# A change to a kernel

A Trainium2 kernel in raw Bass. Each change is traced through the code before it is run; then its result is given, and at the end why.

## The inputs

From the reference program:

~~~python
D_MODEL = 1024
BATCH = 1
SEQ = 256
DEPTH = 1
MEM_LEN = 256
EPS = 1e-6
DA_HEADS = 4
DA_QK_DIM = 64
DA_V_DIM = 2 * DA_QK_DIM
DA_WIDTH = DA_HEADS * DA_V_DIM
QK_WIDTH = DA_HEADS * 2 * DA_QK_DIM
POOL_WINDOWS = (2, 4, 8, 16)
POOL_GROUPS = len(POOL_WINDOWS)
POOL_WIDTH = D_MODEL - DA_WIDTH
POOL_GROUP_DIM = POOL_WIDTH // POOL_GROUPS
MIX_WIDTH = DA_WIDTH + POOL_WIDTH
IN_WIDTH = 2 * QK_WIDTH + DA_WIDTH + POOL_WIDTH
ROPE_THETA = 500000.0
ROPE_DIM = DA_QK_DIM // 4
BLOCK_Q = 128
X_HEADS = 4
X_HEAD_DIM = D_MODEL // X_HEADS
D_FF = -(-(8 * D_MODEL) // (3 * 256)) * 256
DEPTH_2 = 2
CHUNK = 64
N_MEM = 256
HEAD_DIM = 64
MIX_WIDTH_2 = (D_MODEL * 3) // 4
N_MIX_HEADS = MIX_WIDTH_2 // HEAD_DIM
MEM_WIDTH = D_MODEL - MIX_WIDTH_2
N_MEM_HEADS = MEM_WIDTH // HEAD_DIM
D_FF_2 = 2816
DECAY_LORA = 64
AAA_LORA = 64
GATE_LORA = 128
Q_BLOCK = 128
N_MIXERS = 2
N_RWKV = (DEPTH_2 + 1) // 2
N_SB = DEPTH_2 // 2
ALPHA = (2 * DEPTH_2) ** 0.25
LN_EPS = 1e-5
def setup_inputs(seed=0):
    out = dict(first_inputs(seed))
    for name, value in second_inputs(seed + 1).items():
        if name != "x":
            out[name + "_2"] = value
    return out
def setup_inputs(seed=0):
    import zlib
    import numpy as np
    out = dict(_drawn_inputs(seed))
    spreads = {}
    factors = {'lambda_k1': 3.031,
     'lambda_q2': 3.196,
     'g_subln': 4.406,
     'g_mix_post': 3.342,
     'g_x_pre': 3.855,
     'g_mem': 2.754,
     'g_x_post': 4.129,
     'g_ffn_pre': 3.661,
     'g_ffn_post': 5.366,
     'rwkv_w_up_2': 8.0,
     'rwkv_k_k_2': 2.899,
     'rwkv_lnx_g_2': 8.0,
     'rwkv_lnx_b_2': 8.0}
    for name, (base, spread) in spreads.items():
        noise = np.random.default_rng([zlib.crc32(name.encode()), seed]).standard_normal(out[name].shape)
        drawn = base * np.exp(spread * noise) if base else spread * noise
        out[name] = __import__('jax').numpy.asarray(drawn.astype(out[name].dtype))
    for name, factor in factors.items():
        out[name] = (out[name] * factor).astype(out[name].dtype)
    return out
~~~

## The kernel

This version passes the check below. Parts that the changes do not touch are left out, as marked.

~~~python
import math
from contextlib import ExitStack
import numpy as np
import concourse.bass as bass
from concourse import mybir
F32 = mybir.dt.float32
F32R = mybir.dt.float32r
I32 = mybir.dt.int32
ALU = mybir.AluOpType
ACT = mybir.ActivationFunctionType
AX = mybir.AxisListType
P = 128
T = 256
D = 1024
FF = 2816
NF = FF // P
# ... lines 17 to 28 left out
UW = 1024
TOP = 229312
K_ID, K_AM, K_SU, K_IU, K_M1, K_SL, K_LV = 0, 128, 512, 640, 768, 896, 1024
K_ONE, K_SEL2, K_FREQ, K_BO, K_SELH = 1408, 1536, 1538, 1546, 1674
NCST = K_SELH + C7
# ... lines 34 to 41 left out
NV = sum(n for _, n in VROWS)
# ... lines 43 to 49 left out
    def new(self, *names):
        self.n += 1
        for name in names:
            assert self.value.setdefault(name, self.n) == self.n, name
        return self.sem
    def by(self, *name):
        return (self.sem, self.value[name]) if self.written else (self.sem, 1)
class Dry:
    def then_inc(self, sem, n):
        return self
# ... lines 60 to 95 left out
def build_program(nc, I, cst_in, band_in, out):
    es = ExitStack()
    with es:
        sem = lambda n: es.enter_context(nc.semaphore(n))
        sb = lambda n, s, d=F32: es.enter_context(nc.sbuf_tensor(n, s, d))
        pe_done, act_done, dve_done, pool_done = (Steps(sem(n)) for n in ("pe_done", "act_done", "dve_done", "pool_done"))
# ... lines 102 to 108 left out
        ps = [es.enter_context(nc.psum_tensor(f"ps{i}", [P, 512], F32)) for i in range(8)]
# ... lines 110 to 120 left out
        cst = sb("cst", [P, NCST])
# ... lines 122 to 139 left out
        xn, v_sb, u_sb, band, wpool, lam_in, rope, pT, _ = lay(
            inner, ("xn", [P, 2, D]), ("v_sb", [P, 2, 512]), ("u_sb", [P, 2, 512]), ("band", [P, 8 * T]),
            ("wpool", [P, 4, P]), ("lam_in", [P, 4, 64]), ("rope", [P, 16 * 16]), ("aT", [P, 4, 3, P]))
        xn2, pbx, pTx, m2, _ = lay(inner, ("xn2", [P, 2, D]), ("pbx", [P, 4, 2, T]), ("pTx", [P, 2, 2, T]),
# ... lines 144 to 146 left out
        for f in range(5):
            hb, hh, hl, _ = lay(above if f < 2 else base, (f"fhb{f}", [P, 2, 2, 512]), (f"fhh{f}", [P, NF, T], F32R),
# ... lines 149 to 151 left out
        for f, k in SPARE.items():
            eh, el, _ = lay(TOP - 8 * UW * k, (f"{f}eh", [P, k, UW], F32R), (f"{f}el", [P, k, UW], F32R))
# ... lines 154 to 160 left out
        gc, _ = lay(at3, ("rgc", [P, 3840]))
# ... lines 162 to 169 left out
        XI = ga[:, 0:3072].rearrange("p (m t) -> p m t", t=P)
        XIg = lambda g: XI[:, 4 * g:4 * g + 4, :]
        AP = gc[:, 768:3840].rearrange("p (m t) -> p m t", t=P)
        strip = [slice(32 * i, 32 * i + 32) for i in range(4)]
        by_row, by_tile, inverse = junk[:, :], gb[:, 0, :], gb[:, 1, :]
        inverse_by_row, product = by_tile, junk
        def in_halves(a, at_, rows_, cols_):
            return bass.AP(a.tensor, a.offset + at_, [list(a.ap[0]), [16 * 32 + 16, 2], list(rows_), list(cols_)])
        places = (gb[:, 1, :], junk, gb[:, 0, :])
        TI = [a[:, 0:512].rearrange("p (m t) -> p m t", t=P) for a in places]
        Qm = [a[:, 512:768].rearrange("p (m t) -> p m t", t=64) for a in places]
# ... lines 181 to 193 left out
        byh, byl, qT, kT, smq, smo, vt, m3, m3n, sa, sw, spb, spT, _ = lay(
# ... lines 195 to 197 left out
        ident = cst[:, K_ID:K_ID + P]
        C = lambda k, n, p=P: cst[0:p, k:k + n]
        M_ = lambda k, n=P: C(k, n).bitcast(I32)
        hf = [slice(k * T, k * T + T) for k in range(2)]
        hs = [slice(nh * 512, nh * 512 + 512) for nh in range(2)]
        rows = [slice(rb * P, rb * P + P) for rb in range(2)]
# ... lines 204 to 207 left out
            vplace[name] = r0
            r0 += n
        V = lambda name, i=0, n=1: vcol[:, vplace[name] + i:vplace[name] + i + n]
        VB = lambda name: V(name, 0, 6).unsqueeze(2).to_broadcast([P, 6, T])
        R = lambda k: rope[:, 16 * k:16 * k + 16]
        R3 = lambda k: R(k).rearrange("p (b f) -> p b f", b=2)
        nlam = st[:, 66:67]
        plan = weight_units(I)
        NU = len(plan)
        UNITS = {}
        for i, (key, *_) in enumerate(plan):
            UNITS.setdefault(key, []).append(i)
        last_of = lambda layer: UNITS[layer if layer in ("wo0", "wo1") else layer + "d", 0]
        spare_at = {last_of(f)[n - k]: (f, n) for f, k in SPARE.items() for n in range(k)}
        slot_of, former, holds, n_ring = [], [], {}, 0
        for i in range(NU):
            slot_of.append(spare_at.get(i, n_ring % NH))
            n_ring += i not in spare_at
            former.append(holds.get(slot_of[i]))
            holds[slot_of[i]] = i
        def after(name, n0, j=-1):
            turn_of = lambda i: i - NH if i in spare_at else former[i]
            return next((i for i in range(NH, NU) if turn_of(i) > UNITS[name, n0][j]), NU)
        after_first = lambda layer: after(layer if layer in ("wo0", "wo1") else layer + "d", 0, -tail_of(layer))
        def slot(tiles, i):
            if i in spare_at:
                f, n = spare_at[i]
                return spare[f][tiles][:, n, :]
            return (wh, wl)[tiles][:, slot_of[i], :]
        def unit(i):
            _, _, nk, n = plan[i]
            return nk, n, *(slot(t, i).rearrange("p (k n) -> p k n", k=nk) for t in range(2))
        GAINS = [I["g_mix_pre"], I["g_mem"], I["g_mix_post"], I["g_x_pre"], I["g_x_post"], I["g_ffn_pre"], I["g_ffn_post"]]
        for i, j in ((0, 0), (0, 1), (0, 2), (1, 0), (1, 1), (1, 2)):
            GAINS += [I["ln_g_2"][i, j], I["ln_b_2"][i, j]]
        gain_at = lambda n: gb[:, n % 2, :]
        gain_by = lambda n: (gain_in[n % 2], 16 * (n // 2 + n % 2)) if n else (first_gain_in, 16)
        NORMS = {"f1": (7, 0.5, "rw"), "wo0": (9, 1.0, "g2"), "f2": (11, 0.5, "g3"), "f3": (13, 0.5, "sb"),
                 "wo1": (15, 1.0, "g4"), "f4": (17, 0.5, None)}
        TURNS = {"in": (xn, xh, xl, ((2, 3), (4, 5))), "mem": (xn, mh, ml, ((4, 5), (6, 7))),
                 "q": (xn2, xh, xl, ((4, 5), (6, 7))), "m2": (m2, mh, ml, ((0, 1), (6, 7))),
                 "g0": (xn2, xh, xl, ((4, 5), (6, 7)))}
        for name in ("g1", "rw", "g2", "g3", "sb", "g4"):
            TURNS[name] = (x, xh, xl, ((4, 5), (6, 7)))
        TO_FFN = ["g0", "g1", "g2", "g3", "g4"]
        wide_of = lambda c: min(512, FF - 512 * c) // T
        fmem = lambda f: ffn_tiles[f][0][:, :, :, :].rearrange("p s b n -> p (s b n)").rearrange("p (b n) -> p b n", b=2)
        wide_q = lambda h, tb: [(xqT[:, 2 * h + j, rows[tb]], kxT[:, 2 * h + j, :]) for j in range(2)]
        half_q = lambda mq: (lambda h, tb: [(mq[64 * (h % 2):64 * (h % 2) + 64, h // 2, rows[tb]],
                                             mk2[64 * (h % 2):64 * (h % 2) + 64, h // 2, :])])
        wide_v = lambda h: [lambda mb, j=j: vx[:, mb, (2 * h + j) * P:(2 * h + j + 1) * P] for j in range(2)]
        half_v = lambda h: [lambda mb: mv2[:, mb, (h // 2) * P:(h // 2) * P + P]]
        MEMS = {"x": (256 ** -0.5, wide_q, wide_v, pbx, pTx, (4, 5), (4, 5), (2, 3)),
                "r": (0.125, half_q(mqT), half_v, rpb, rpT, (6, 7, 4, 5), (6, 7), (6, 7)),
                "s": (0.125, half_q(smq), half_v, spb, spT, (6, 7), (0, 1), (0, 1))}
        mem_st = lambda h, k: st[:, 128 + 8 * h + k:130 + 8 * h + k]
        KEYS = (slice(0, P), slice(P, 3 * P))
        pbuf = qk[:, 0:2, :].rearrange("p b d -> p (b d)")[:, 0:1536].rearrange("p (s m k) -> p s m k", s=2, m=2)
        sc8 = 64 ** -0.5
        da_banks = lambda h: (4, 5) if h % 2 == 0 else (6, 7)
        da_st = lambda h, k, i, m=0, n=2: st[:, 72 + 16 * (h % 2) + 4 * k + 2 * i + m:72 + 16 * (h % 2) + 4 * k + 2 * i + m + n]
        pooled_T = xn[:, :, :].rearrange("p b d -> p (b d)")[:, 0:1024].rearrange("p (g t) -> p g t", g=4)
        bandv = band[:, :].rearrange("p (s g t) -> p s g t", s=2, g=4)
        dan = u_sb
        H = lambda h, ck: (slice(64 * (h % 2), 64 * (h % 2) + 64), h // 2, rows[ck])
        cut_ = lambda a, bl, w: a.rearrange("p (n two b) -> p n two b", two=2, b=bl)[:, :, w, :]
        NB = (4, 2)
        heads = lambda q: range(8 * q, 8 * q + 2 * NB[q])
        hcol = lambda h: slice(64 * (h % 8), 64 * (h % 8) + 64)
        wide = lambda a, q: a[:, 512 * q:512 * q + P * NB[q]]
        hd = lambda a: a.rearrange("p (h d) -> p h d", d=64)
        z_slot = {j: k % 3 for k, j in enumerate((18, 6, 8, 10, 0, 2, 4, 12, 14, 16))}
        z_before = {10: 18, 0: 6, 2: 8, 4: 10, 12: 0, 14: 2, 16: 4}
        z_tile = lambda j: {0: Rr, 1: Kk, 2: Vv, 3: DD}[j // 6][:, j % 6:j % 6 + 2, :]
        z_by = lambda j: dve_done.by("zt", j)
        omu = st[:, 200:220]
        twelve = lambda a: a.rearrange("p c (n t) -> p (c n) t", t=P)
        RW_OF = {n0 // P + 2 * q: n0 for n0, n in RW for q in range(n // T)}
# ... lines 286 to 291 stand in the diff
                sp.dma_start(raw[:, i % NR, :].rearrange("p (k n) -> p k n", k=nk), src).then_inc(raw_in[i % NR], 16)
            x_rows = I["x"][0].rearrange("(b p) d -> p b d", p=P)
            sp.dma_start(x[:, 0, :], x_rows[:, 0, :]).then_inc(x_in[0], 16)
            sp.dma_start(gain_at(0), GAINS[0].partition_broadcast(P)).then_inc(first_gain_in, 16)
            sp.dma_start(cst[:, 0:P], cst_in[:, 0:P]).then_inc(id_in, 16)
            load(0)
            sp.dma_start(x[:, 1, :], x_rows[:, 1, :]).then_inc(x_in[1], 16)
            for i in range(1, NR):
                load(i)
            for i in range(NR, NU):
                sp.wait_ge(*dve_done.by("lo", i - NR))
                load(i)
            for rb in range(2):
                sp.wait_ge(*dve_done.by("norm", "f4", rb, 1))
                sp.dma_start(out[0, rows[rb], :], x[:, rb, :]).then_inc(x_out, 16)
            sp.wait_ge(x_out, 32)
        def pool_program(pool):
            def gain(n, *free):
                if free:
                    pool.wait_ge(*free)
                pool.dma_start(gain_at(n), GAINS[n].partition_broadcast(P)).then_inc(gain_in[n % 2], 16)
            def power(key, var, rs):
                pool.wait_ge(*dve_done.by("ms", *key))
                pool.tensor_tensor(rs, var, mhalf[:, 0:var.free_size()], ALU.pow).then_inc(pool_done.new(("rs", *key)), 1)
            def row_power(key, rb):
                power((key, rb), st[:, rb:rb + 1], st[:, 2 + rb:3 + rb])
            def sum_power(key, rb):
                power((key, rb), st[:, 12 + rb:13 + rb], st[:, 14 + rb:15 + rb])
            def var_power(key, rb):
                power((key, rb), st[:, 17 + 2 * rb:18 + 2 * rb], st[:, 20 + rb:21 + rb])
            pool.memset(mhalf[:, :], -0.5).then_inc(pool_done.new(("half",)), 1)
            pool.wait_ge(*pool_done.by("half"))
            row_power("in", 0)
            row_power("in", 1)
            pool.dma_start(cst[:, P:NCST], cst_in[:, P:NCST]).then_inc(tab_in, 16)
            pool.dma_start(vx[:, :, :], I["mem"][0].rearrange("(b p) d -> p b d", p=P)).then_inc(mem_in, 16)
            gain(1)
            for name, n in VROWS:
                src = I[name]
                if len(src.shape) == 3:
                    src = src.rearrange("a h d -> (a h d)")
                elif len(src.shape) == 2:
                    src = src.rearrange("a d -> (a d)")
                pool.dma_start(vrow[vplace[name]:vplace[name] + n, :], src.rearrange("(r p) -> r p", p=P)).then_inc(vec_in, 16)
            for j, name in enumerate(("lambda_q1", "lambda_q2", "lambda_k1", "lambda_k2")):
                pool.dma_start(lam_in[:, j, :], I[name].partition_broadcast(P)).then_inc(lam_sem, 16)
            pool.dma_start(pos_i[:, :], I["positions"].rearrange("a (b p) -> p (a b)", p=P),
                           allow_slow_non_contiguous=True).then_inc(pos_in, 16)
            row_power("mem", 0)
            row_power("mem", 1)
            pool.dma_start(band[:, :], band_in).then_inc(band_sem, 16)
            pool.dma_start(wpool[:, :, :], I["w_pool"].rearrange("g c d -> c g d")).then_inc(wpool_in, 16)
            for i in range(2):
                power(("dan", i), st[:, 104 + 4 * i:108 + 4 * i], st[:, 112 + 4 * i:116 + 4 * i])
            gain(2, *dve_done.by("xn", "in", 1))
            gain(3, *dve_done.by("xn", "mem", 1))
            sum_power("mix", 0)
            sum_power("mix", 1)
            row_power("q", 0)
            row_power("q", 1)
            pool.wait_ge(*pe_done.by("dn", "mix", 1))
            pool.dma_start(m2[:, :, :], I["mem_2"][0].rearrange("(b p) d -> p b d", p=P)).then_inc(mem_in, 16)
            gain(4, *dve_done.by("scaled", "mix", 1))
            gain(5, *dve_done.by("xn", "q", 1))
            sum_power("xo", 0)
            row_power("g0", 0)
            sum_power("xo", 1)
            row_power("g0", 1)
            gain(6, *dve_done.by("scaled", "xo", 1))
            sum_power("f0", 0)
            sum_power("f0", 1)
            gain(7, *dve_done.by("xn", "g0", 1))
            gain(8, *dve_done.by("scaled", "f0", 1))
            var_power("f1", 0)
            var_power("f1", 1)
            pool.wait_ge(*dve_done.by("T", "rw", 1, 1))
            pool.dma_start(wab[0:64, :], I["rwkv_w_up_2"][0]).then_inc(lora_in, 16)
            pool.dma_start(wab[64:128, :], I["rwkv_a_up_2"][0]).then_inc(lora_in, 16)
# ... lines 370 to 375 left out
            pool.memset(XI, 0.0).then_inc(pool_done.new(("xi0",)), 1)
# ... lines 377 to 405 left out
            for o, k in ((0, K_SU), (P, K_ONE), (2 * P, K_SU)):
                pool.tensor_copy(m3[:, o:o + P], C(k, P)).then_inc(pool_done.new(("m3", o)), 1)
# ... lines 408 to 435 left out
        def act_program(act):
# ... lines 437 to 452 left out
            def turn(name, rb):
                _, hi, _, banks = TURNS[name]
# ... lines 455 to 476 left out
            def one(key, h):
                scale, _, _, pb, _, banks, *_ = MEMS[key]
# ... lines 479 to 482 left out
            def turned_p(key, h):
                _, _, _, _, pT_, _, banks, _ = MEMS[key]
                act.wait_ge(*pe_done.by("pT", key, h))
                copy(pT_[:, h % 2, :, :], pair(banks[h % len(banks)]), "pT", key, h)
            def two(key, h):
# ... lines 488 to 491 left out
                else:
                    o = slice(64 * (h % 2), 64 * (h % 2) + 64)
                    copy((mo if key == "r" else smo)[o, h // 2, :], ps[bank][o, 0:T], "two", key, h)
            def ffn(f, last):
                hb, hh, _ = ffn_tiles[f]
# ... lines 497 to 649 left out
            square_sum("xo", 0)
            more()
            act.wait_ge(*dve_done.by("added", "xo", 0, 1))
            square_row("g0", 0, x[:, 0, :], "sq", "xo", 0, 1)
            more()
            act.wait_ge(*act_done.by("sq", "g0", 0))
            square_sum("xo", 1)
# ... lines 657 to 659 left out
            act.wait_ge(*dve_done.by("added", "xo", 1, 1))
            square_row("g0", 1, x[:, 1, :], "sq", "xo", 1, 1)
# ... lines 662 to 698 left out
            def rows_of(g):
                act.wait_ge(*dve_done.by("gram", g, 1))
                for i in range(4):
                    copy(by_row[strip[i], 256 * g:256 * g + 256].rearrange("p (m t) -> p m t", t=32),
                         AP[strip[i], 8 * g:8 * g + 8, strip[i]], "by_row", g, i)
# ... lines 704 to 756 left out
            for i in range(4):
                copy(*inverse_in(0, i), "xi", 0, i)
# ... lines 759 to 771 left out
            for q in range(2):
                turned("v_t1", q, 2 + q, NB[q], Vtm[:, 1, :])
            for i in range(NI + 2):
                if i < NI:
                    act.wait_ge(*pe_done.by("xt", i))
                    if i == 2:
                        act.wait_ge(*dve_done.by("xi", 1, 3))
                    copy(TI[i % 3], four(i % 2), "ti", i)
# ... lines 780 to 855 left out
            def O(c):
                act.wait_ge(*pe_done.by("O", c))
                for k in range(2):
                    o = slice(64 * k, 64 * k + 64)
# ... lines 860 to 940 left out
        def dve_program(dve):
# ... lines 942 to 950 left out
            def tt(o, a, b, op, *label):
                dve.tensor_tensor(o, a, b, op).then_inc(dve_done.new(label), 1)
# ... lines 953 to 960 left out
            def turn_half(name, rb, g):
                _, hi, lo, banks = TURNS[name]
# ... lines 963 to 990 left out
            def ln_add(name):
# ... lines 992 to 1003 left out
                def centre(rb):
                    dve.wait_ge(*dve_done.by("mean", name, rb))
                    dve.wait_ge(*gain_by(n))
                    for nh, s in enumerate(hs):
# ... lines 1008 to 1012 left out
                def norm(rb):
                    dve.wait_ge(*pool_done.by("rs", name, rb))
                    dve.wait_ge(*gain_by(n + 1))
                    for nh, s in enumerate(hs):
# ... lines 1017 to 1038 left out
            def ffn(f, last):
# ... lines 1040 to 1046 left out
                for c in range(1, 6):
# ... lines 1048 to 1053 left out
                    for q in range(wide_of(c)):
                        h, kt = hb[:, c % 2, q, :], slice(4 * c + 2 * q, 4 * c + 2 * q + 2)
# ... lines 1056 to 1061 left out
            def one(key, h):
                scale_, _, _, pb, _, banks, *_ = MEMS[key]
# ... lines 1064 to 1103 left out
            tt(R3(0), st[:, 68:70].unsqueeze(2).to_broadcast([P, 2, 8]), C(K_FREQ, 8).unsqueeze(1).to_broadcast([P, 2, 8]),
# ... lines 1105 to 1111 left out
            for k, c in enumerate((c1, c2, 2 * math.pi - c1 - c2)):
# ... lines 1113 to 1127 left out
            for rb in range(2):
                v = qk[:, rb, :].rearrange("p (h d) -> p h d", d=64)
                t1, t2 = v[:, :, 0:8], v[:, :, 8:16]
                cs, sn = (z[:, rb, :].unsqueeze(1).to_broadcast([P, 16, 8]) for z in (R3(2), R3(3)))
# ... lines 1132 to 1143 left out
            def maxima(h):
                s = h % 2
                for m in range(2):
                    dve.wait_ge(*pe_done.by("sc", h, m))
                    tt(pbuf[:, s, m, :], ps[da_banks(h)[m]][:, 0:384], C(K_AM, 384), ALU.add, "masked", h, m)
# ... lines 1149 to 1153 left out
            def weights(h):
# ... lines 1155 to 1159 left out
                tt(o2, o2, nlam.to_broadcast([P, 2]), ALU.mult, "sc_lam", h)
# ... lines 1161 to 1186 left out
            for i in range(2):
# ... lines 1188 to 1193 left out
                tt(dan[:, i, :].rearrange("p (h d) -> p h d", h=4), ps[4 + i][:, :].rearrange("p (h d) -> p h d", h=4),
                   st[:, 112 + 4 * i:116 + 4 * i].unsqueeze(2).to_broadcast([P, 4, P]), ALU.mult, "dan", i)
# ... lines 1196 to 1235 left out
            sum_mean("xo", 0)
            scale("xo", 0, 4, tmp)
            add("xo", 0, tmp)
# ... lines 1239 to 1241 left out
            sum_mean("xo", 1)
            scale("xo", 1, 4, tmp)
            turn("g0", 0)
            add("xo", 1, tmp)
# ... lines 1246 to 1265 left out
                tt(dst, dst, zs[:, z_slot[j], :, 0:T - 1], ALU.add, "zt", j)
            def scan(q):
                for k in range(2):
                    c = 2 * q + k
                    dve.wait_ge(*act_done.by("ld", c))
                    for n in range(2):
                        dve.tensor_tensor_scan(w1[:, c, rows[n]], C(K_ONE, P), LD[:, c, rows[n]], 0.0, ALU.mult,
                                               ALU.add).then_inc(dve_done.new(("scan" if n else "scan0", c)), 1)
            def unit_k(q):
                two_, b = slice(2 * q, 2 * q + 2), (4, 6, 7)[q]
                dve.wait_ge(*pe_done.by("unit", q))
                tt(KK[:, two_, :], KK[:, two_, :], pair(b), ALU.mult, "uk", q)
                tt(AA[:, two_, :], AA[:, two_, :], pair(b), ALU.mult, "u", q)
            lo_to(after("rw", 2304))
            z_in(18)
            lo_to(after("rw", 768, 2))
            scan(0)
            lo_to(after("rw", 768, 3))
            scan(1)
            z_in(6)
            z_in(8)
            lo_to(after("rw", 1280, 0))
            scan(2)
            L4 = w1.rearrange("p c (n t) -> p c n t", t=P)
            dve.wait_ge(*dve_done.by("scan", 5))
            tt(decay[:, :, 1:P + 1], twelve(w1), twelve(w1)[:, :, 63:64].to_broadcast([P, 12, P]), ALU.subtract, "lr")
            tt(zsc[:, :], L4[:, :, 0, P - 1], L4[:, :, 0, 63], ALU.subtract, "zsc0")
            dve.wait_ge(*dve_done.by("zsc0"))
            tt(zsc[:, :], zsc[:, :], L4[:, :, 1, 63], ALU.add, "zsc")
            lo_to(after("rw", 1280, 1))
            z_in(10)
            dve.wait_ge(*dve_done.by("zt", 10))
            tt(KK[:, :, :], Kk[:, :, :], VB("rwkv_k_k_2"), ALU.mult, "kk")
            lo_to(after("rw", 0, 0))
            dve.wait_ge(*act_done.by("a", 5))
            stt(BV[:, :, :], AA[:, :, :], -1.0, VB("rwkv_k_a_2"), ALU.add, ALU.mult, "ka")
            dve.wait_ge(*dve_done.by("kk"))
            stt(AA[:, :, :], KK[:, :, :], -1.0, AA[:, :, :], ALU.mult, ALU.mult, "nb")
            dve.wait_ge(*pe_done.by("norms"))
            ts(i24[:, :], ps[4][:, 0:24], 1e-24, None, ALU.max, ALU.bypass, "n2max")
            dve.wait_ge(*dve_done.by("n2max"))
            dve.reciprocal(i24[:, :], i24[:, :]).then_inc(dve_done.new(("n2",)), 1)
            lo_to(after("rw", 0, 1))
            dve.wait_ge(*act_done.by("e1"))
            tt(twelve(KK), twelve(KK), decay[:, :, 0:P], ALU.mult, "kp")
            dve.wait_ge(*dve_done.by("nb"))
            tt(AA[:, :, :], AA[:, :, :], w1, ALU.mult, "b")
            lo_to(after("rw", 0, 3))
            stt(Kk[:, :, :], BV[:, :, :], 1.0, Kk[:, :, :], ALU.add, ALU.mult, "k1")
            dve.wait_ge(*dve_done.by("b"))
            unit_k(0)
            unit_k(1)
            unit_k(2)
            lo_to(after("rw", 512, 0))
            z_in(0)
            z_in(2)
            def gram_a(g):
                for par in range(2):
                    dve.wait_ge(*pe_done.by("gram", g, par))
                    tt(AP[:, 8 * g + par:8 * g + 8:2, :], four((4, 6, 4)[g] + par),
                       C(K_SL, P).unsqueeze(1).to_broadcast([P, 4, P]), ALU.mult, "gram", g, par)
            def substitute(j):
                n, m = 15 - j, j + 1
                of = product[:, 0:2 * n * m].rearrange("p (s i c) -> p s i c", s=2, c=m)
                below = in_halves(inverse, 32 * m, [32, n], [1, m])
                if j:
                    dve.wait_ge(*dve_done.by("inverse", j - 1))
                tt(of, in_halves(by_tile, 33 * j + 1, [1, n], [0, m]), in_halves(inverse, 32 * j, [0, n], [1, m]),
                   ALU.mult, "product", j)
                dve.wait_ge(*dve_done.by("product", j))
                tt(below, below, of, ALU.add, "inverse", j)
            def one_x(h):
                _, _, _, _, _, banks, *_ = MEMS["r"]
                dve.wait_ge(*pe_done.by("one", "r", h))
                reduce(mem_st(h, 0), pair(banks[h]), ALU.max, "mx", "r", h)
                dve.wait_ge(*dve_done.by("mx", "r", h))
                ts(mem_st(h, 2), mem_st(h, 0), -0.125, None, ALU.mult, ALU.bypass, "nm", "r", h)
# ... lines 1343 to 1356 stand in the diff
                dve.wait_ge(*(pool_done.by("bm1", g) if ck else pool_done.by("mr0")))
                dve.copy_predicated(of(BM[ck], par), M_(K_SU, 2 * P).unsqueeze(1).to_broadcast([P, 2, 2 * P]),
                                    pair(b0)).then_inc(dve_done.new(("bm", ck, g, par)), 1)
                dve.wait_ge(*pe_done.by("gb", ck, g, par))
                dve.copy_predicated(of(MR[ck], 1 - par), M_(K_IU).unsqueeze(1).to_broadcast([P, 2, P]),
                                    ps[b0 + 1][:, 0:T].rearrange("p (k t) -> p k t", k=2)).then_inc(dve_done.new(("mr", ck, g, par)), 1)
            def z_of(q):
                dve.wait_ge(*pe_done.by("zst", q))
                for k in range(NB[q]):
                    c = 4 * q + k
                    stt(Z0[:, c, :], ps[4 + q][:, k * P:k * P + P], zsc[:, c:c + 1], C(K_BO, P), ALU.mult, ALU.mult, "z0s", c)
            gram_a(0)
            gram_a(1)
            lo_to(after("rw", 512, 1))
            z_in(4)
            gram_a(2)
            lo_to(after("rw", 1536, 0))
            dve.wait_ge(*pool_done.by("unit"))
            for g in range(3):
                for i in range(4):
                    dve.wait_ge(*act_done.by("by_row", g, i))
            dve.transpose(by_tile, by_row.rearrange("p (m j) -> p j m", j=32)).then_inc(dve_done.new(("by_tile",)), 1)
            dve.wait_ge(*dve_done.by("by_tile"))
            for j in range(3):
                substitute(j)
            lo_to(after("rw", 1536, 1))
            for j in range(3, 15):
                substitute(j)
            dve.wait_ge(*dve_done.by("inverse", 14))
            dve.transpose(inverse_by_row.rearrange("p (m i) -> p i m", i=32), inverse).then_inc(dve_done.new(("inverse_by_row",)), 1)
            dve.wait_ge(*dve_done.by("inverse_by_row"))
            dve.wait_ge(*pool_done.by("xi0"))
            for i in range(4):
                dve.tensor_copy(*inverse_in(1, i)).then_inc(dve_done.new(("xi", 1, i)), 1)
            z_in(12)
            z_in(14)
            z_in(16)
            one_x(0)
            one_x(1)
            for i in range(NI + 2):
                if i < NI:
                    if i == 2:
                        dve.wait_ge(*act_done.by("xi", 0, 3))
                    inv_a(i)
                if i >= 2:
                    inv_b(i - 2)
                if i < 2:
                    one_x(i + 2)
                if i < 4:
                    shares("r", i)
                elif i == 4:
                    dve.wait_ge(*dve_done.by("k1"))
                    dve.wait_ge(*act_done.by("rk", 5))
                    tt(BV[:, :, :], BV[:, :, :], Kk[:, :, :], ALU.mult, "bonus")
                elif i == 5:
                    dve.wait_ge(*dve_done.by("bonus"))
                    tt(Kk[:, :, :], Kk[:, :, :], w1, ALU.mult, "kh")
                elif i == 6:
                    tt(twelve(Rr), twelve(Rr), decay[:, :, 1:P + 1], ALU.mult, "r")
                elif i < 13:
                    lo_to(min(after("rw", 2560), split[0] + 1))
                for name, *to in FILL.get(i, ()):
                    if name == "bv":
                        q, = to
                        two_ = slice(2 * q, 2 * q + 2)
                        dve.wait_ge(*pe_done.by("bo", q))
                        tt(BV[:, two_, :], Vv[:, two_, :], pair(6 + q % 2), ALU.mult, "bv", q)
                    elif name == "gram_b":
                        gram_b(0, *to, 6)
            dve.wait_ge(*act_done.by("ze"))
            gram_b(1, 0, 0, 0)
            gram_b(1, 0, 1, 2)
            z_of(0)
            gram_b(1, 1, 0, 0)
            z_of(1)
            gram_b(1, 1, 1, 2)
            gram_b(1, 2, 0, 6)
# ... lines 1434 to 1437 left out
            for ck in range(2):
                S = lambda k, q: st[:, 144 + 12 * k + 8 * q:144 + 12 * k + 8 * q + 2 * NB[q]]
                each = lambda a, q: a.unsqueeze(2).to_broadcast([P, 2 * NB[q], 64])
# ... lines 1441 to 1458 left out
            for q in range(3):
                two_ = slice(2 * q, 2 * q + 2)
# ... lines 1461 to 1487 left out
            def O(c):
                for k in range(2):
                    o = slice(64 * k, 64 * k + 64)
# ... lines 1491 to 1549 left out
        def pe_program(pe):
            def mm(o, l, r, start, stop):
                return pe.matmul(o, l, r, start=start, stop=stop, skip_group_check=True)
# ... lines 1553 to 1585 left out
            def w_chunk(name, n0, hi, lo, banks, turned=None):
                kt = 0
                for j, i in enumerate(UNITS[name, n0]):
                    nk, n, h, l = unit(i)
                    pe.wait_ge(*dve_done.by("lo", i))
                    for k in range(nk):
                        if turned and kt % 4 == 0:
                            pe.wait_ge(*dve_done.by("T", turned, 1, kt // 4))
                        for c in range(n // P):
                            o, s = ps[banks[c // 2]][:, hf[c % 2]], slice(c * P, c * P + P)
# ... lines 1596 to 1602 left out
            def through(chunk_):
                for _ in chunk_:
                    pass
            def down(name, layer, hi, lo, order):
                units, tail = UNITS[name, 0], tail_of(layer)
                def part(n, rb):
                    _, _, h, l = unit(units[n])
# ... lines 1610 to 1614 left out
                for n, i in enumerate(units):
# ... lines 1616 to 1629 left out
            def turn_half(name, rb, g):
                src, _, _, banks = TURNS[name]
# ... lines 1632 to 1652 left out
            def one(key, h):
                _, pairs, _, _, _, banks, *_ = MEMS[key]
                for tb in range(2):
                    ab = pairs(h, tb)
                    for j, (l, r) in enumerate(ab):
                        last = mm(pair(banks[h % len(banks)])[:, tb, :], l, r, j == 0, j == len(ab) - 1)
                last.then_inc(pe_done.new(("one", key, h)), 1)
            def ones(key, h0):
                _, pairs, _, _, _, banks, *_ = MEMS[key]
# ... lines 1662 to 1667 left out
            def turned_p(key, h):
                _, _, _, pb, _, _, banks, _ = MEMS[key]
# ... lines 1670 to 1675 left out
            def two(key, h):
                _, _, tiles, _, pT_, _, _, banks = MEMS[key]
                pe.wait_ge(*act_done.by("pT", key, h))
                for j, tile in enumerate(tiles(h)):
# ... lines 1680 to 1713 left out
            for j in x_chunk("w_in", 512, xh, xl, (2, 3)):
                if j == 1:
                    pe.wait_ge(vec_in, 16 * len(VROWS))
                    pe.transpose(ps[6][:, 0:NV], vrow[0:NV, :], cst[0:NV, 0:NV]).then_inc(pe_done.new(("vrow",)), 1)
# ... lines 1718 to 1733 left out
            def scores(h):
                for i in range(2):
                    for m in range(2):
                        d = slice(64 * m, 64 * m + 64)
# ... lines 1738 to 1842 left out
            for n in down("w_xo", "xo", *of_x, range(8)):
# ... lines 1844 to 1854 left out
            pe.wait_ge(*dve_done.by("xn", "g0", 0))
            turn("g0", 0)
            def turn_g0(name, layer, rb):
                pe.wait_ge(*dve_done.by("xn", name, rb))
                turn(name, rb)
            pe.wait_ge(*act_done.by("mk2"))
            ffn(0, "g0", turn_g0, None)
            turn_added("g1", "f0", 0)
            ffn(1, "g1", turn_added, "f0")
            for j in range(2):
                x_half("mkv", 256, j, 0, mh, ml, (2, 3))
                x_half("mkv", 256, j, 1, mh, ml, (2, 3))
            turn_normed("rw", "f1", 1)
            def f_wa(q):
                for k in range(2):
                    s_ = slice((2 * q + k) * P, (2 * q + k + 1) * P)
                    w = mm(ps[4 + q % 2][:, hf[k]], wab[0:64, s_], DD[0:64, 0, :], True, True)
                    a = mm(ps[6 + q % 2][:, hf[k]], wab[64:128, s_], DD[64:128, 0, :], True, True)
                    if k:
                        w.then_inc(pe_done.new(("fw", q)), 1)
                        a.then_inc(pe_done.new(("fa", q)), 1)
            def f_unit(q):
                for k in range(2):
                    last = mm(ps[(4, 6, 7)[q]][:, hf[k]], C(K_SELH + (2 * q + k) * P, P, 12), iT[:, :], True, True)
                last.then_inc(pe_done.new(("unit", q)), 1)
            through(w_chunk("rw", 2304, xh, xl, (0,), "rw"))
            pe.wait_ge(*act_done.by("mv2", 1))
            for j in w_chunk("rw", 768, xh, xl, (2, 3)):
                if j == 2:
                    pe.wait_ge(lora_in, 48)
                    pe.wait_ge(*act_done.by("dw"))
                    f_wa(0)
                elif j == 3:
                    f_wa(1)
            pe.wait_ge(*act_done.by("z", 18))
            for j in w_chunk("rw", 1280, xh, xl, (0,)):
                if j == 0:
                    pe.wait_ge(*act_done.by("a", 1))
                    f_wa(2)
            def gram_a(g):
                for n in range(4):
                    for par in range(2):
                        ck, h = divmod(8 * g + 2 * n + par, 12)
                        last = mm(four((4, 6, 4)[g] + par)[:, n, :], KK[H(h, ck)], AA[H(h, ck)], True, True)
                        if n == 3:
                            last.then_inc(pe_done.new(("gram", g, par)), 1)
            pe.wait_ge(*act_done.by("z", 8))
            for j in w_chunk("rw", 0, xh, xl, (2, 3)):
                if j == 2:
                    pe.wait_ge(*act_done.by("kk2"))
                    for tb in range(2):
                        for c in range(6):
                            last = mm(ps[4][:, 12 * tb + 2 * c:12 * tb + 2 * c + 2], LD[:, c, rows[tb]], C(K_SEL2, 2), True, True)
                    last.then_inc(pe_done.new(("norms",)), 1)
            pe.wait_ge(*act_done.by("z", 10))
            pe.wait_ge(*act_done.by("i24"))
            for tb in range(2):
                last = pe.transpose(ps[5][0:12, rows[tb]], i24[:, 12 * tb:12 * tb + 12], ident)
            last.then_inc(pe_done.new(("iT",)), 1)
            for j in w_chunk("rw", 512, xh, xl, (0,)):
                if j == 0:
                    pe.wait_ge(*act_done.by("iT"))
                    f_unit(0)
                    f_unit(1)
                    f_unit(2)
            pe.wait_ge(*dve_done.by("kp"))
            pe.wait_ge(*dve_done.by("u", 1))
            gram_a(0)
            pe.wait_ge(*dve_done.by("u", 2))
            gram_a(1)
            pe.wait_ge(*act_done.by("z", 2))
            for j in w_chunk("rw", 1536, xh, xl, (2, 3)):
                if j == 0:
                    pe.wait_ge(*dve_done.by("gram", 0, 1))
                    gram_a(2)
            pe.wait_ge(*act_done.by("z", 4))
            through(w_chunk("rw", 2048, xh, xl, (0,)))
            pe.wait_ge(*act_done.by("z", 12))
# ... lines 1933 to 1955 stand in the diff
                    last = pe.transpose(ps[bank][:, k * P:k * P + P], src[:, 4 * q + k, rows[tb]], ident)
                last.then_inc(pe_done.new((name, q)), 1)
            def gram_b(ck, g, par, b0):
                for k in range(2):
                    a, b = H(4 * g + 2 * k + par, ck), H(4 * g + 2 * k + 1 - par, ck)
                    mm(ps[b0][:, 2 * k * P:2 * k * P + P], Kk[a], KK[a], True, True)
                    other = mm(ps[b0 + 1][:, k * P:k * P + P], AA[b], Rr[b], True, True)
                    last = mm(ps[b0][:, 2 * k * P + P:2 * k * P + 2 * P], Kk[a], Rr[a], True, True)
                other.then_inc(pe_done.new(("gb", ck, g, par)), 1)
                last.then_inc(pe_done.new(("ga", ck, g, par)), 1)
            def state_of(b, q, k, side):
                c = 4 * q + k
                mm(ps[b][:, k * P:k * P + P], side[:, c, P:2 * P], Z0[:, c, :], True, False)
            def u_of(ck, q):
                for h in heads(q):
                    last = mm(ps[(2 if ck else 6) + q][:, hcol(h)], XI[:, 12 * ck + h, :], Xs[:, 64 * h:64 * h + 64], True, True)
                last.then_inc(pe_done.new(("u", ck, q)), 1)
            def z_of(q):
                for k in range(NB[q]):
                    s_ = slice((4 * q + k) * P, (4 * q + k + 1) * P)
                    mm(ps[4 + q][:, k * P:k * P + P], khT[:, s_], Vtm[:, 0, s_], True, False)
                    last = mm(ps[4 + q][:, k * P:k * P + P], nbT[:, s_], Us[0][:, s_], False, True)
                last.then_inc(pe_done.new(("zst", q)), 1)
            def o_of(ck, q, b):
                for h in heads(q):
                    if ck and h % 2 == 0:
                        state_of(b, q, h // 2 - 4 * q, Rr)
                    mm(ps[b][:, hcol(h)], BM[ck][:, h, P:2 * P], Vtm[:, ck, 64 * h:64 * h + 64], ck == 0, False)
                    last = mm(ps[b][:, hcol(h)], MR[ck][:, h, :], Us[ck][:, 64 * h:64 * h + 64], False, True)
                last.then_inc(pe_done.new(("o", ck, q)), 1)
            def gate_of(q):
                for k in range(2):
                    c = 2 * q + k
                    last = mm(ps[(2, 3, 2)[q]][:, hf[k]], gup[:, c * P:c * P + P], DD[:, 1, :], True, True)
                last.then_inc(pe_done.new(("gate", q)), 1)
            pe.wait_ge(*dve_done.by("gram", 2, 1))
            pe.wait_ge(*dve_done.by("zt", 16))
            for q in range(2):
                tiles_turned("v_t0", Vv, 0, q, q)
            pe.wait_ge(*act_done.by("mqT"))
            ones("r", 0)
            ones("r", 2)
            pe.wait_ge(*act_done.by("z", 14))
            for q in range(2):
                tiles_turned("v_t1", Vv, 1, q, 2 + q)
            for i in range(NI + 2):
                if i < NI:
                    inv_a(i)
                if i >= 2:
                    inv_b(i - 2)
                for name, *to in FILL.get(i, ()):
                    if name == "two":
                        two("r", *to)
                    elif name == "pT":
                        h, = to
                        if h >= 2:
                            pe.wait_ge(*act_done.by("two", "r", h - 2))
                        turned_p("r", h)
                    elif name == "nb_t":
                        q, = to
                        pe.wait_ge(*act_done.by("two", "r", 2 + q))
                        tiles_turned("nb_t", AA, 0, q, 6 + q)
                    elif name == "kh_t":
                        q, = to
                        pe.wait_ge(*act_done.by("nb_t", q))
                        pe.wait_ge(*dve_done.by("kh"))
                        tiles_turned("kh_t", Kk, 0, q, 6 + q)
                    elif name == "bv":
                        q, = to
                        if q < 2:
                            pe.wait_ge(*act_done.by("kh_t", q))
                        else:
                            pe.wait_ge(*dve_done.by("bv", 0))
                        pe.wait_ge(*dve_done.by("bonus"))
                        mm(ps[6 + q % 2][:, :], C(K_BO, P), BV[:, 2 * q:2 * q + 2, :], True, True).then_inc(pe_done.new(("bo", q)), 1)
                    elif name == "gram_b":
                        g, par = to
# ... lines 2033 to 2044 left out
                if i >= NI:
                    pe.wait_ge(*act_done.by("x", 0, 1))
                    pe.wait_ge(*dve_done.by("xi", NI - 4))
# ... lines 2048 to 2050 left out
            pe.wait_ge(*dve_done.by("qm", NI - 1))
            gram_b(1, 0, 1, 2)
            pe.wait_ge(*dve_done.by("xi", NI - 2))
# ... lines 2054 to 2057 left out
            pe.wait_ge(*dve_done.by("xi", NI - 1))
# ... lines 2059 to 2110 left out
            def S(c):
# ... lines 2112 to 2115 left out
                for k in range(2):
                    o = slice(64 * k, 64 * k + 64)
                    mm(ps[4 + k][:, 0:T], kT[o, c, 0:P], qT[o, c, :], True, True)
                for k in range(2):
                    o = slice(64 * k, 64 * k + 64)
                    mm(ps[4 + k][:, T:384], kT[o, c, P:T], qT[o, c, P:T], True, True).then_inc(pe_done.new(("S", 2 * c + k)), 1)
            def L(h):
                b, s = ps[6 + h % 2 if h < FIRST else 2], sa[:, h % NS, :]
                tri, ones = C(K_SL, P), C(K_ONE, P)
# ... lines 2125 to 2228 left out
def constants():
# ... lines 2230 to 2237 left out
    for lv in range(6):
        b = 2 << lv
        odd = (np.arange(64) // b) * 2 * b + b + np.arange(64) % b
        row = np.arange(P)[:, None]
        c[:, K_LV + 64 * lv:K_LV + 64 * lv + 64] = (row // (2 * b) == odd[None, :] // (2 * b)) & (row // b % 2 == 0)
# ... lines 2243 to 2280 left out
~~~

## The check

Each version is built for the chip and then run in the instruction-level simulator with its race detector on. The run must end, and the outputs must be finite and agree with the reference within bounds. A version can fail by a data race, a semaphore race, a deadlock, NaN or inf, wrong values, a read of memory that it has not written, or a refusal by the build. The simulator fills memory that was never written with NaN and refuses most reads of bytes that still belong to an earlier tile.

## Change 1, to the kernel above

~~~diff
--- before.py
+++ after.py
@@ -286,6 +286,11 @@
         inverse_in = lambda ck, i: (XI[strip[i], 12 * ck:12 * ck + 12, strip[i]],
                                     inverse_by_row[strip[i], :].rearrange("p (m i) -> p m i", i=32)[:, 12 * ck:12 * ck + 12, :])
         level = lambda i: (3 + i // 6, i % 6)
+        halves = [slice(64 * r, 64 * r + 64) for r in range(2)]
+        odd_of = lambda g, r, bl: XI[halves[r], 4 * g:4 * g + 4, halves[r]].rearrange(
+            "p m (n two b) -> p m n two b", two=2, b=bl)[:, :, :, 1, :]
+        even = halves[0]
+        at_step = lambda i: slice(256 * (i % 2), 256 * (i % 2) + 128)
         def sync_program(sp):
             def load(i):
                 _, src, nk, _ = plan[i]
@@ -1343,14 +1348,26 @@
             def inv_a(i):
                 lv, g = level(i)
                 dve.wait_ge(*pe_done.by("q", i))
-                tt(Qm[i % 3], ps[2 + i % 2][:, 0:256].rearrange("p (k t) -> p k t", k=4),
-                   C(K_LV + 64 * lv, 64).unsqueeze(1).to_broadcast([P, 4, 64]), ALU.mult, "qm", i)
+                if lv == 5:
+                    dve.tensor_copy(Qm[i % 3][even, :, :], ps[2 + i % 2][even, 0:256].rearrange("p (k t) -> p k t", k=4)).then_inc(
+                        dve_done.new(("qm", i)), 1)
+                else:
+                    for r, half in enumerate(halves):
+                        tt(Qm[i % 3][half, :, 0:32], ps[2 + r][half, at_step(i)].rearrange("p (k t) -> p k t", k=4),
+                           cst[half, K_LV + 64 * lv + 32 * r:K_LV + 64 * lv + 32 * r + 32].unsqueeze(1).to_broadcast([64, 4, 32]),
+                           ALU.mult, *(("qm", i) if r else ("qm_low", i)))
             def inv_b(i):
                 lv, g = level(i)
                 bl = 2 << lv
-                xo = cut_(XIg(g).rearrange("p m t -> p (m t)"), bl, 1)
                 dve.wait_ge(*pe_done.by("inv", i))
-                tt(xo, xo, ps[4 + i % 2][:, 0:256].rearrange("p (n b) -> p n b", b=bl), ALU.add, "xi", i)
+                if lv == 5:
+                    dve.tensor_copy(XI[even, 4 * g:4 * g + 4, 64:128],
+                                    ps[4 + i % 2][even, 0:256].rearrange("p (k t) -> p k t", k=4)).then_inc(dve_done.new(("xi", i)), 1)
+                else:
+                    for r, half in enumerate(halves):
+                        xo = odd_of(g, r, bl)
+                        tt(xo, xo, ps[4 + r][half, at_step(i)].rearrange("p (k n b) -> p k n b", k=4, b=bl), ALU.add,
+                           *(("xi", i) if r else ("xi_low", i)))
             def gram_b(ck, g, par, b0):
                 of = lambda a, p: a[:, 4 * g + p:4 * g + p + 3:2, :]
                 dve.wait_ge(*pe_done.by("ga", ck, g, par))
@@ -1933,23 +1950,34 @@
             through(w_chunk("rw", 2560, xh, xl, (2,)))
             def inv_a(i):
                 lv, g = level(i)
-                bT, bQ = ps[i % 2], ps[2 + i % 2]
+                bT = ps[i % 2]
                 pe.wait_ge(*(act_done.by("ti", i - 2) if i >= 2 else act_done.by("v_t0", i)))
                 pe.wait_ge(*(dve_done.by("xi", i - 6) if i >= 6 else (dve_done if i >= 3 else act_done).by("xi", i // 3, 3)))
                 for k in range(4):
                     last = pe.transpose(bT[:, k * P:k * P + P], XI[:, 4 * g + k, :], ident)
                 last.then_inc(pe_done.new(("xt", i)), 1)
-                pe.wait_ge(*(dve_done.by("qm", i - 2) if i >= 2 else act_done.by("v_t1", i)))
+                pe.wait_ge(*(dve_done.by("qm", i - 2) if i >= 2 else act_done.by("v_t1", 1)))
                 for k in range(4):
-                    last = mm(bQ[:, 64 * k:64 * k + 64], AP[:, 4 * g + k, :], cut_(XI[:, 4 * g + k, :], 2 << lv, 1), True, True)
+                    if lv == 5:
+                        last = mm(ps[2 + i % 2][even, 64 * k:64 * k + 64], AP[64:128, 4 * g + k, even], XI[64:128, 4 * g + k, 64:128],
+                                  True, True)
+                    else:
+                        for r, half in enumerate(halves):
+                            last = mm(ps[2 + r][half, at_step(i)][:, 32 * k:32 * k + 32], AP[half, 4 * g + k, half],
+                                      cut_(XI[half, 4 * g + k, half], 2 << lv, 1), True, True)
                 last.then_inc(pe_done.new(("q", i)), 1)
             def inv_b(i):
-                b = ps[4 + i % 2]
-                pe.wait_ge(*(dve_done.by("xi", i - 2) if i >= 2 else act_done.by("e", "r", 2 + i, 1)))
+                lv, _ = level(i)
+                pe.wait_ge(*(dve_done.by("xi", i - 2) if i >= 2 else act_done.by("e", "r", 3, 1)))
                 pe.wait_ge(*act_done.by("ti", i))
                 pe.wait_ge(*dve_done.by("qm", i))
                 for k in range(4):
-                    last = mm(b[:, 64 * k:64 * k + 64], TI[i % 3][:, k, :], Qm[i % 3][:, k, :], True, True)
+                    if lv == 5:
+                        last = mm(ps[4 + i % 2][even, 64 * k:64 * k + 64], TI[i % 3][even, k, even], Qm[i % 3][even, k, :], True, True)
+                    else:
+                        for r, half in enumerate(halves):
+                            last = mm(ps[4 + r][half, at_step(i)][:, 32 * k:32 * k + 32], TI[i % 3][half, k, half],
+                                      Qm[i % 3][half, k, 0:32], True, True)
                 last.then_inc(pe_done.new(("inv", i)), 1)
             def tiles_turned(name, src, tb, q, bank):
                 for k in range(NB[q]):
~~~

### Trace

1. Hunks in order.
 - Helpers: `halves` (partitions 0–63, 64–127), `odd_of`, `even`, `at_step(i)` = columns 0:128 or 256:384.
 - DVE `inv_a`: reads banks 2 and 3, writes `Qm`, labels `qm_low`/`qm`; at lv 5 one copy.
 - DVE `inv_b`: reads banks 4 and 5, updates `XI`, labels `xi_low`/`xi`; at lv 5 one copy.
 - PE `inv_a`: 64-row matmuls into banks 2 and 3; first wait becomes `v_t1`, 1.
 - PE `inv_b`: the same into banks 4 and 5; first wait becomes `e r 3 1`.

2. Levels. `level = (3 + i // 6, i % 6)`, with six levels in the constants, gives lv 3 for i=0..5, lv 4 for i=6..11 and lv 5 from i=12. NI is set in an omitted line; 18 fits. Block sizes are 16, 32 and 64.

3. Is the algebra kept below lv 5? XI is then zero outside its two 64×64 diagonal blocks, because the pool memset clears it and `inverse_in` fills only strips on the diagonal. The contraction over k in `half` therefore loses only zeros, and the removed output rows were masked. Mask columns 32r..32r+31 at lv 3 name odd columns 16–31 and 48–63 for r=0 and the same plus 64 for r=1. At lv 4 they name 32–63 and 96–127. `cut_` on the half picks the same 32 columns. Values agree.

4. At lv 5 the output is `AP[64:128, even]` transposed times `XI[64:128, 64:128]`, landing on rows 0–63. The old mask kept exactly those rows (`row // 64 % 2 == 0`). The second product uses `TI[even, k, even]`. The target `XI[even, ..., 64:128]` was zero, so a copy equals the old addition. All 64 columns of `Qm` in the even half are written by the copy before PE reads them; below lv 5 only 0:32 are written and only 0:32 are read. No NaN comes from there.

5. Are the operands legal? `odd_of` is partition, 4, n, b: three free dims. `in_halves` in the passing `substitute` already gives `tensor_tensor` operands with three free dims. Matmul starts are 0 or 64 and r=1 output starts at 64, matching 64-wide tiles. Each DVE instruction has one PSUM input, and its operands start in the same quadrant. The build has no visible objection.

6. Row tiles: could r=0 and r=1 matmuls meet in one bank? The Trainium skill's PSUM page warns that different row tiles may not write one bank at the same time. Here `ps[2 + r]` and `ps[4 + r]` separate them. At i=12 row tile 64 writes bank 2, which i=11 wrote from row tile 0; full-array transposes `xt` 12 stand between in PE order. No PE wait between them covers q(11), so that place is not shown to hold.

7. First trips. i=0 now writes both banks 2 and 3; `v_t1`,1 is a later count than `v_t1`,0, so both evacuations are covered. `inv_b(0)` writes banks 4 and 5, last used by `one("r", 2)` and `one("r", 3)`; `e r 3 1` covers both. Could that earlier wait deadlock? DVE issues `one_x(3)` at its i=1, before `inv_b(0)`. The ACT line that makes `e r 3` is left out, so its place in that queue is unseen; nothing printed shows a cycle.

8. Counts: `xi` and `qm` are labelled on the r=1 instruction, and `dve_done` counts every increment, so their waits include `xi_low` and `qm_low`. `Qm[i % 3]` reuse: DVE has waited for `inv` i-3 in the preceding trip. That is covered.

9. Now the banks between adjacent steps. Formerly q of step i went to bank 2 + i%2, so the DVE read of step i and the PE write of step i+1 lay in different banks. Now i=2 writes bank 2 partitions 0–63 columns 0:128 and bank 3 partitions 64–127 columns 0:128. i=3 writes the same banks and partitions, columns 256:384. The bytes are disjoint, but bank and quadrants are the same.

10. Does anything order DVE's read for i=2 before PE's q for i=3? After q(2), PE runs `inv_b(0)`, which waits for `e r 3 1`, `ti` 0 and `qm` 0; then any FILL work of i=2; then `inv_a(3)`, waiting for `ti` 1, `xi` 1 3 and `qm` 1. None is `qm` 2. DVE's `inv_a(2)` waits only for `q` 2. So reads of bank 2, partitions 0–63 by `qm_low` 2 and writes there by q(3) are unordered.

11. A middle trip, i=7: q(7) waits for `qm` 5, `ti` 5 and `xi` 1; `inv_b(4)` before it waits for `xi` 2, `ti` 4, `qm` 4. Still no `qm` 6. FILL lists are not printed, but `FILL` could only add a delay unless it waits, directly or through another engine, on a late DVE label, and that cannot be so at every trip from printed branches: the labels they wait for, `kh`, `bonus` and `bv` among them, are single events. The hazard repeats over i=1..12.

12. The second product has the same shape. `inv(i)` writes banks 4 and 5 after `xi` i-2, while DVE may be adding `xi` i-1 from banks 4 and 5, same partitions, other column half. PE between them waits on `ti` i+1, `xi` i-4 and `qm` i-1, none of which is `xi` i-1. A second unordered pair of the same kind.

13. Does the column split save it? The PSUM page says to guard by bank × quadrant, not by address: a TensorE write against a VectorE read raises the collision even with disjoint columns, and can return wrong data. The `start=True` clearing touches only written-bits, and every matmul is a whole group, so that part does no harm.

14. Last trips. At lv 5, i=12 writes bank 2 columns 0:256 while `qm_low` 11 may read bank 2 columns 256:384: the same conflict. From i=13 the banks alternate again and it disappears. After the loop, `gram_b(1, 0, 1, 2)` waits for `qm` NI-1 before banks 2 and 3.

15. Weighing: algebra, shapes, counts and reuse of bytes come out right. What remains includes the lost bank alternation, a PE write beside a DVE read of one bank and quadrant with no ordering wait. It is met first around q(1) against `qm` 0. One unprinted matter is whether the race detector judges PSUM by bank or by bytes; by bytes these reads and writes would pass. The forecast is a race of the bank-conflict kind.

Verdict before the run: it fails with a data race (chance of passing: 40 in 100).

### Result

The version failed with a data race.

~~~text
PsumBankConflict: PSUM bank conflict (core 0): DVE READ(ps2) and the earlier PE WRITE(ps2) both use PSUM bank 2, partitions 0-31, and nothing orders them: the earlier instruction is PE instruction #4288 and engine DVE is only synchronized with PE instructions through #4277.
Prior Instruction I-10485 :  PE Matmult out=[dt.float32@ps2_set+352:[[512, 64], [1, 32]]] in=[dt.float32@rga_109_set+912:[[3080, 64], [32, 2], [1, 16]], dt.float32@rgc_111_set+1664:[[3840, 64], [1, 64]]] start_tensor_calc=True stop_tensor_calc=True tile_size=(64, 64) tile_position=(0, 0) 
Current Instruction I-4573 : DVE TensorTensor wait:S[pe_done]>=325 out=[dt.float32@gb_set+1536:[[2048, 64], [64, 4], [1, 32]]] in=[dt.float32@ps2_set:[[512, 64], [1, 128]], dt.float32@cst_set+1216:[[2442, 64], [0, 4], [1, 32]]] op=AluOpType.mult  update:S[dve_done]++1
~~~

## Trying a fix

Steps 9 and 10 found this fault. `cst_set+1216` is the lv 3, r=0 mask, and `gb_set+1536` makes the DVE read `qm_low` 0; `ps2_set+352` is k=3 of PE's q(1). Step 12's second product shares it. Alternating bank with `i + r` separates both.

~~~diff
--- before.py
+++ after.py
@@ -1354,5 +1354,5 @@
                 else:
                     for r, half in enumerate(halves):
-                        tt(Qm[i % 3][half, :, 0:32], ps[2 + r][half, at_step(i)].rearrange("p (k t) -> p k t", k=4),
+                        tt(Qm[i % 3][half, :, 0:32], ps[2 + (i + r) % 2][half, at_step(i)].rearrange("p (k t) -> p k t", k=4),
                            cst[half, K_LV + 64 * lv + 32 * r:K_LV + 64 * lv + 32 * r + 32].unsqueeze(1).to_broadcast([64, 4, 32]),
                            ALU.mult, *(("qm", i) if r else ("qm_low", i)))
@@ -1367,5 +1367,5 @@
                     for r, half in enumerate(halves):
                         xo = odd_of(g, r, bl)
-                        tt(xo, xo, ps[4 + r][half, at_step(i)].rearrange("p (k n b) -> p k n b", k=4, b=bl), ALU.add,
+                        tt(xo, xo, ps[4 + (i + r) % 2][half, at_step(i)].rearrange("p (k n b) -> p k n b", k=4, b=bl), ALU.add,
                            *(("xi", i) if r else ("xi_low", i)))
             def gram_b(ck, g, par, b0):
@@ -1964,5 +1964,5 @@
                     else:
                         for r, half in enumerate(halves):
-                            last = mm(ps[2 + r][half, at_step(i)][:, 32 * k:32 * k + 32], AP[half, 4 * g + k, half],
+                            last = mm(ps[2 + (i + r) % 2][half, at_step(i)][:, 32 * k:32 * k + 32], AP[half, 4 * g + k, half],
                                       cut_(XI[half, 4 * g + k, half], 2 << lv, 1), True, True)
                 last.then_inc(pe_done.new(("q", i)), 1)
@@ -1977,5 +1977,5 @@
                     else:
                         for r, half in enumerate(halves):
-                            last = mm(ps[4 + r][half, at_step(i)][:, 32 * k:32 * k + 32], TI[i % 3][half, k, half],
+                            last = mm(ps[4 + (i + r) % 2][half, at_step(i)][:, 32 * k:32 * k + 32], TI[i % 3][half, k, half],
                                       Qm[i % 3][half, k, 0:32], True, True)
                 last.then_inc(pe_done.new(("inv", i)), 1)
~~~

Adjacent steps now use different banks in each partition half, reuse after two steps keeps its `qm` or `xi` wait, and r=0 and r=1 still use separate banks. At i=12 the low half of banks 2 and 4 is also free. No count changes. The remaining risk is a hidden deadlock: `inv_b(0)` waits for `e r 3 1`, whose left-out ACT place may follow `ti` 3. A pass is more likely than not. Chance of passing: 76 in 100.

The patched version passed the check.

The run confirms that no unordered bank conflict is left; the patched version was not run on a chip. The patch cures the fault, adds no wait and keeps the split products. The column alternation of `at_step` stays but no longer separates adjacent steps. The edits for banks 2 and 3 and for banks 4 and 5 were tested only together. The forecast's deadlock risk rested on left-out ACT lines; the run met none.

## Why change 1 failed

The rule is that of the Trainium skill's PSUM page: TensorE and VectorE in one bank × quadrant at once collide even on disjoint columns, a hardware error that can bring wrong data, although the bytes do not overlap. Before the change, `ps[2 + i % 2]` and `ps[4 + i % 2]` put adjacent steps in different banks, so the waits for `qm` and `xi` of step i-2 were enough.

The trace in hindsight. Steps 9 and 10 decided it. Step 15's open doubt, whether the detector judges by bank or by bytes, is settled: by bank and partitions, whatever the columns. Its guess of where the conflict is met first was right.

Step 12 misnames two waits: between `inv` i-1 and `inv` i PE waits for `ti` i and `qm` i, not `ti` i+1 and `qm` i-1, besides `xi` i-4 and `xi` i-2. DVE issues `qm` i before `xi` i-1, so the step's conclusion stands.

The second pair in step 12, banks 4 and 5, was not reported by the failing run; the patched version removes it with `ps[4 + (i + r) % 2]`. NI and the FILL lists rested on left-out lines, as did the ACT order in step 7; the patched version keeps the wait for `e r 3 1` and ran to the end, so that wait causes no deadlock.

To carry over. When a change moves PSUM results between banks and columns, check every two accesses by different engines that may run at once: they need different banks, different quadrants, or a wait that orders them. Disjoint columns alone do not separate them.
